# A change to a kernel

A Trainium2 kernel in Tile. Each change is traced through the code before it is run; then its result is given, and at the end why.

## The inputs

From the reference program:

~~~python
D_MODEL = 2048
BATCH = 1
SEQ = 256
DEPTH = 1
HEAD_DIM = 128
N_HEADS_DSA = 8
N_HEADS_MOBA = 8
KV_LATENT = 256
IDX_HEADS = 16
IDX_DIM = 64
DSA_TOPK_MAX = 256
MOBA_BLOCK = 256
MOBA_TOPK_MAX = 3
N_MEM = 256
N_HEADS_MEM = 4
D_FF = -(-8 * D_MODEL // (3 * 256)) * 256
ATTN_Q_BLOCK = 128
MOBA_Q_BLOCK = 64
DSA_WIDTH = N_HEADS_DSA * HEAD_DIM
MOBA_WIDTH = N_HEADS_MOBA * HEAD_DIM
MEM_WIDTH = N_HEADS_MEM * HEAD_DIM
SPLIT_SIZES = (DSA_WIDTH, KV_LATENT, IDX_HEADS * IDX_DIM, IDX_DIM, IDX_HEADS,
               MOBA_WIDTH, MOBA_WIDTH, MOBA_WIDTH, D_MODEL, D_MODEL)
IN_WIDTH = sum(SPLIT_SIZES)
ALPHA = (2.0 * DEPTH) ** 0.25
BETA = (8.0 * DEPTH) ** -0.25
LN_EPS = 1e-5
CHUNK = 64
Q_BLOCK = 128
N_HEADS = 4
BRANCH_W = N_HEADS * HEAD_DIM
N_BRANCH = 3
LEFT_CHUNKS = 8
BAND = (LEFT_CHUNKS + 1) * CHUNK
MAX_REL = 128
N_REL = 2 * MAX_REL + 1
QKVG_COLS = N_BRANCH * 4 * BRANCH_W
IN_COLS = QKVG_COLS + N_HEADS + N_BRANCH * D_MODEL
EPS = 1e-6
NEG = -1e30
def setup_inputs(seed=0):
    out = dict(first_inputs(seed))
    for name, value in second_inputs(seed + 1).items():
        if name != "x":
            out[name + "_2"] = value
    return out
def setup_inputs(seed=0):
    import zlib
    import numpy as np
    out = dict(_drawn_inputs(seed))
    spreads = {}
    factors = {'b_gate': 8.0,
     'kv_norm_g': 8.0,
     'idx_k_norm_g': 8.0,
     'idx_k_norm_b': 8.0,
     'norm_g_2': 7.067,
     'b_f_2': 64.0,
     'b_gate_2': 8.0,
     'qk_norm_g_2': 8.0}
    for name, (base, spread) in spreads.items():
        noise = np.random.default_rng([zlib.crc32(name.encode()), seed]).standard_normal(out[name].shape)
        drawn = base * np.exp(spread * noise) if base else spread * noise
        out[name] = __import__('jax').numpy.asarray(drawn.astype(out[name].dtype))
    for name, factor in factors.items():
        out[name] = (out[name] * factor).astype(out[name].dtype)
    return out
~~~

## The kernel

This version passes the check below. Parts that the changes do not touch are left out, as marked.

~~~python
import numpy as np
from contextlib import ExitStack
import concourse.bass as bass
import concourse.tile as tile
from concourse import mybir
from concourse.masks import make_identity
F32 = mybir.dt.float32
F32R = mybir.dt.float32r
AF = mybir.ActivationFunctionType
OP = mybir.AluOpType
AX = mybir.AxisListType
PSUM = bass.MemoryType.PSUM
S = 256
D = 2048
D_FF = 5632
ALPHA = 2.0 ** 0.25
LN_EPS = 1e-5
EPS = 1e-6
NEG = -1e30
FLOOR = -3.0e38
TAKEN = -3.3e38
SCALE = 128.0 ** -0.5
N_U = 25
N_W = 6
N_R = 6
TAIL = 8
HEAD = 8
V_CUT = 2
PLAN = (0, 3, 1, 4, 2, 5, 6, 7)
FAST = (0, 1, 2)
FFN_GROUPS = ((0, 3), (3, 6), (6, 9), (9, 11))
C_QD, C_KV, C_QI, C_KI, C_WI, C_QM, C_KM, C_VM, C_GA, C_GB = (
    0, 1024, 1280, 2304, 2368, 2384, 3408, 4432, 5456, 7504)
def build(ctx, tc, nc, a):
    def pool(name, bufs, space=None):
        return ctx.enter_context(tc.tile_pool(name=name, bufs=bufs, **({"space": space} if space else {})))
    const = pool("const", 1)
    units = pool("units", N_U)
    raws = pool("raws", N_R)
    his = pool("his", N_W)
    los = pool("los", N_W)
    tmps = pool("tmps", 6)
    bbs = pool("bbs", 3)
    smalls = pool("smalls", 24)
    stat = pool("stat", 4)
    hi1s = pool("hi1s", 2)
    lo1s = pool("lo1s", 2)
    ps_g = pool("ps_g", 4, PSUM)
    ps_m = pool("ps_m", 4, PSUM)
    def unit(shape, dtype=F32, name="u"):
        return units.tile(shape, dtype, name=name, tag="u")
    def tmp(shape, name="tmp"):
        return tmps.tile(shape, F32, name=name, tag="tmp")
    def small(shape, name="sm"):
        return smalls.tile(shape, F32, name=name, tag="sm")
    def tok(tt):
        return slice(tt * 128, (tt + 1) * 128)
    ident = const.tile([128, 128], F32, name="ident")
    make_identity(nc, ident)
    eps5 = const.tile([128, 1], F32, name="eps5")
    nc.vector.memset(eps5, LN_EPS)
    eps6 = const.tile([128, 1], F32, name="eps6")
    nc.vector.memset(eps6, EPS)
    dist1 = const.tile([128, 256], F32, name="dist1")
    nc.gpsimd.iota(dist1, pattern=[[1, 256]], base=-128, channel_multiplier=-1,
                   allow_small_or_imprecise_dtypes=True)
    dist = [dist1[:, 128:], dist1]
    def later(name, fill, strictly=0, tt=1):
        m = const.tile([128, 128 * (tt + 1)], F32, name=name)
        nc.gpsimd.memset(m, 0.0)
        nc.gpsimd.affine_select(out=m, in_=m, compare_op=OP.is_ge, fill=fill, base=128 * tt - strictly,
                                pattern=[[-1, 128 * (tt + 1)]], channel_multiplier=1)
        return m
    c1, s1 = later("causal", NEG), later("strict", NEG, 1)
    causal, strict = [c1[:, 128:], c1], [s1[:, 128:], s1]
    def bcast_load(t, row_ap, n):
        nc.gpsimd.dma_start(t, bass.AP(tensor=row_ap.tensor, offset=row_ap.offset, ap=[[0, 128], [1, n]]))
    def bias_tile(row_ap):
        t = bbs.tile([128, 512], F32, name="bb", tag="bb")
        bcast_load(t, row_ap, 512)
        return t
    def split(src, hi, lo):
        nc.scalar.copy(hi, src)
        nc.vector.tensor_sub(lo, src, hi.bitcast(F32))
    def load_w(chunk_ap, kn, n, pieces=1):
        parts = []
        for k0 in range(0, kn, 2):
            raw = raws.tile([128, 2, n], F32, name="raw", tag="raw")
            for i in range(pieces):
                q = slice(2 * i // pieces, 2 * (i + 1) // pieces)
                nc.sync.dma_start(raw[:, q, :], chunk_ap[:, k0 + q.start:k0 + q.stop, :])
            hi = his.tile([128, 2, n], F32R, name="hi", tag="hi")
            lo = los.tile([128, 2, n], F32R, name="lo", tag="lo")
# ... lines 94 to 98 left out
    def mm3(ps, act, w, tt, first, last):
        ah, al = act
        wh, wl = w
        nc.tensor.matmul(ps, ah[:, tok(tt)], wh, start=first, stop=False)
        nc.tensor.matmul(ps, ah[:, tok(tt)], wl, start=False, stop=False)
        nc.tensor.matmul(ps, al[:, tok(tt)], wh, start=False, stop=last)
    def gemm_panels(panels, n=512, head=0, tail=0):
        items = [(p, k) for p, (_, acts, _) in enumerate(panels) for k in range(len(acts))]
        cut = len(items) - tail
        groups = ([items[:head]] if head else []) + [[i] for i in items[head:cut]] + ([items[cut:]] if tail else [])
        pss, w = {}, {}
        for g in groups:
            for p, k in g:
                if (p, k) not in w:
                    ap = panels[p][0]
                    for i, part in enumerate(load_w(ap[k // 4].rearrange("p (k n) -> p k n", n=n), 4, n)):
                        w[p, k + i] = part
            for tt in range(2):
                for p, k in g:
                    _, acts, evac = panels[p]
                    if tt == 0 and (p, k) == (0, 4):
                        flush()
                    if (p, tt) not in pss:
                        pss[p, tt] = ps_g.tile([128, 512], F32, name="ps_g", tag="ps_g")[:, :n]
                    last = k == len(acts) - 1
                    mm3(pss[p, tt], acts[k], w[p, k], tt, k == 0, last)
                    if tt and k % 2:
                        spare()
                    if last:
                        evac(tt, pss[p, tt])
    def gemm(w_ap, acts, evac, n=512, **kw):
        gemm_panels([(w_ap, acts, evac)], n, **kw)
    def sums_of(pr, q):
        full = tmps.tile([128, 2, 256], F32, name="sfull", tag="tmp")
        nc.vector.tensor_add(full, pr[0][:, 2 * q:2 * q + 2, :].bitcast(F32), pr[1][:, 2 * q:2 * q + 2, :].bitcast(F32))
        z = tmps.tile([128, 4, 128], F32, name="ssum", tag="tmp")
        a11, a21 = full[:, 0, tok(0)], full[:, 0, tok(1)]
        a12, a22 = full[:, 1, tok(0)], full[:, 1, tok(1)]
        nc.vector.tensor_sub(z[:, 0, :], a21, a22)
        nc.vector.tensor_sub(z[:, 1, :], z[:, 0, :], a11)
        nc.vector.tensor_sub(z[:, 2, :], a11, a21)
        nc.vector.tensor_add(z[:, 3, :], a12, z[:, 1, :])
        u = unit([128, 2, 4, 128], F32R, "sums")
        split(z, u[:, 0], u[:, 1])
        return [(u[:, 0, i, :], u[:, 1, i, :]) for i in range(4)]
    idle_q = []
    def spare(n=1):
        while idle_q and n:
            idle_q.pop(0)()
            n -= 1
    later_q = []
    def flush():
        while later_q:
            later_q.pop(0)()
    def sums_later(sums, prs):
        def one(i):
            sums[i] = sums_of(prs[i // 2], i % 2)
        return [lambda i=i: one(i) for i in FAST]
    def mm3s(ps, act, w, first, last):
        (ah, al), (wh, wl) = act, w
        nc.tensor.matmul(ps, ah, wh, start=first, stop=False)
        nc.tensor.matmul(ps, ah, wl, start=False, stop=False)
        nc.tensor.matmul(ps, al, wh, start=False, stop=last)
    def duo(w0, w1, evacs, acts, sums, plan=PLAN, dest=None):
        n = 512
        aps = [w0, w1]
        P = [[ps_g.tile([128, n], F32, name="ps_g", tag="ps_g") for _ in range(2)] for _ in range(2)]
# ... lines 166 to 170 left out
        N = {}
        def at(i, k, tt):
            h, l = acts[2 * i + k]
            return h[:, tok(tt)], l[:, tok(tt)]
        def block(p, i, k):
            j = 2 * i + k
            return aps[p][j // 4].rearrange("p (k n) -> p k n", n=n)[:, j % 4, :]
        def into(tt, p, act, w):
            used[tt][p] += 1
            mm3s(P[tt][p], act, w, used[tt][p] == 1, used[tt][p] == total[tt][p])
        def raw_tile():
            return raws.tile([128, 2, n], F32, name="raw", tag="raw")
        def two(src):
            h = his.tile([128, 2, n], F32R, name="hi", tag="hi")
            l = los.tile([128, 2, n], F32R, name="lo", tag="lo")
            split(src, h, l)
            return (h[:, 0, :], l[:, 0, :]), (h[:, 1, :], l[:, 1, :])
        def seven(i):
# ... lines 189 to 198 left out
            h = hi1s.tile([128, n], F32R, name="hi1", tag="hi1")
            l = lo1s.tile([128, n], F32R, name="lo1", tag="lo1")
# ... lines 201 to 203 left out
            if not N:
                for m in ("1", "5", "7", "6"):
                    N[m] = ps_m.tile([128, n], F32, name="ps_m", tag="ps_m")
# ... lines 207 to 229 left out
        def combine():
            e = dest or [unit([128, 2, n], F32, "add") for _ in range(2)]
            for tt in range(2):
                for p in range(2):
                    add[tt, p] = e[p][:, tt, :]
            nc.scalar.copy(add[0, 0], N["1"])
            nc.vector.tensor_add(add[1, 0], add[0, 0], N["6"])
            nc.vector.tensor_sub(add[0, 1], N["5"], add[1, 0])
            nc.vector.tensor_add(add[1, 0], add[1, 0], N["7"])
            nc.vector.tensor_sub(add[1, 1], N["5"], add[1, 0])
        def finish(tt, p):
            if add:
                nc.vector.tensor_add(add[tt, p], add[tt, p], P[tt][p])
                evacs[p](tt, add[tt, p])
            else:
                evacs[p](tt, P[tt][p])
        rest, flushed = list(plan), False
        while rest:
            i = rest.pop(0)
            if i in sums:
                seven(i)
                if i == fast[-1]:
                    combine()
                    flush()
                    flushed = True
            elif len(rest) <= 1:
                eight([i] + rest)
                rest = []
            else:
                eight([i])
                if not fast and not flushed:
                    flush()
                    flushed = True
        return
    def acts_of(pairs):
        return [(h[:, i, :], l[:, i, :]) for h, l in pairs for i in range(4)]
    def pair(name):
        return (unit([128, 4, 256], F32R, name + "h"), unit([128, 4, 256], F32R, name + "l"))
    def transpose4(src):
        pt = ps_m.tile([128, 4, 128], F32, name="ps_t", tag="ps_m")
        for i in range(4):
            nc.tensor.transpose(pt[:, i, :], src[:, i * 128:(i + 1) * 128], ident)
        return pt
    def to_pair(src, pr, tt):
        pt = transpose4(src)
        split(pt, pr[0][:, :, tok(tt)], pr[1][:, :, tok(tt)])
    def to_unit(src, u, tt):
        nc.scalar.copy(u[:, :, tok(tt)], transpose4(src))
    def load_T(ap4, c, name, pieces=1, after=None, queue=None):
        u = unit([128, 4, 256], F32, name + "raw")
        src = ap4[c].rearrange("p (k t) -> p k t", t=256)
        pr = pair(name)
        for i in range(pieces):
            q = slice(4 * i // pieces, 4 * (i + 1) // pieces)
            (queue or nc.sync).dma_start(u[:, q, :], src[:, q, :])
            n = max(pieces, 2) // pieces
            for h in range(n):
# ... lines 287 to 291 left out
    def rsqrt(out, var, eps):
        nc.scalar.activation(out, var, AF.Sqrt, bias=eps)
        nc.vector.reciprocal(out, out)
    def scores(q, k, tt, w):
        ps = ps_m.tile([128, 2, 256], F32, name="ps_a", tag="ps_m")
        for i in range(2):
            nc.tensor.matmul(ps[:, i, :w], q[i][:, tok(tt)], k[i][:, :w], start=True, stop=True)
        return ps
    def normalise(p, rs):
        r = small([128, 2], "rinv")
        nc.vector.reciprocal(r, rs)
        for i in range(2):
            nc.vector.tensor_scalar(p[:, i, :], p[:, i, :], r[:, i:i + 1], None, op0=OP.mult)
    def softmax(sb, w):
        nm = small([128, 2], "nmax")
        nc.vector.tensor_reduce(nm, sb[:, :, :w], AX.X, OP.max, negate=True)
        rs = small([128, 2], "rsum")
        for i in range(2):
            nc.scalar.activation(sb[:, i, :w], sb[:, i, :w], AF.Exp, bias=nm[:, i:i + 1],
                                 accum_out=rs[:, i:i + 1])
        normalise(sb[:, :, :w], rs)
    def weigh(ps, v, causal_keys=True):
        o = ps_m.tile([128, 2, 256], F32, name="ps_a", tag="ps_m")
        for i in range(2):
            pt = ps_m.tile([128, 4, 128], F32, name="ps_t", tag="ps_m")
# ... lines 317 to 319 left out
            if causal_keys:
                nc.tensor.transpose(pt[:, 2, :], ps[1][:, i, 128:256], ident)
            else:
                nb = 4
                nc.tensor.transpose(pt[:, 2, :], ps[0][:, i, 128:256], ident)
                nc.tensor.transpose(pt[:, 3, :], ps[1][:, i, 128:256], ident)
            pT = tmp([128, 4, 128], "pT")
            nc.scalar.copy(pT[:, :nb, :], pt[:, :nb, :])
            nc.tensor.matmul(o[:, i, :], v(i, 0), pT[:, 0:2, :], start=True, stop=False)
            nc.tensor.matmul(o[:, i, 256 - 128 * (nb - 2):], v(i, 1), pT[:, 2:nb, :], start=False, stop=True)
        return o
    def stream_parts(src, name, panels, first=False, queue=None):
        pss, loaded = {}, {}
        def load(c0, c1):
            for c in range(c0, c1):
                if c not in loaded:
                    loaded[c] = load_T(src, c, name, queue=queue)
        def part(c0, c1):
            for c in range(c0, c1):
                w0 = {}
                def first_w(i):
                    if i % 2 == 0:
                        ap = panels[0][0][c].rearrange("p (k n) -> p k n", n=512)
                        w0[i // 2] = load_w(ap[:, i:i + 2, :], 2, 512, 2)
                lead = first and c == 0
                if lead:
                    loaded[c] = load_T(src, c, name, 4, first_w)
                load(c, c + 1)
                acts = acts_of([loaded[c]])
                if c == 1:
                    flush()
                for p, (w_ap, evac) in enumerate(panels):
                    if c == 0:
                        pss[p] = [ps_g.tile([128, 512], F32, name="ps_g", tag="ps_g") for _ in range(2)]
                    if lead and p == 0:
                        w = w0[0] + w0[1]
                    else:
                        w = load_w(w_ap[c].rearrange("p (k n) -> p k n", n=512), 4, 512)
                    for i in range(4):
                        for tt in range(2):
                            mm3(pss[p][tt], acts[i], w[i], tt, c == 0 and i == 0, c == 3 and i == 3)
                    if c == 3:
                        for tt in range(2):
                            evac(tt, pss[p][tt])
            return [loaded[c] for c in range(c0, c1)]
        part.load = load
        return part
    def stream(src, name, panels, first=False):
        return stream_parts(src, name, panels, first)(0, 4)
    def warm(func, after):
        nc.scalar.activation(small([128, 1], "warm"), after, func, bias=eps5, scale=0.0)
    def into_T(u, sc=None):
        def ev(tt, ps):
            t = tmp([128, 512])
            scaled_copy(t, ps, sc, tt)
            to_unit(t, u, tt)
        return ev
    def scaled_copy(out, ps, sc, tt):
        if sc is None:
            nc.scalar.copy(out, ps)
        else:
            nc.scalar.activation(out, ps, AF.Identity, scale=sc[tt])
    qidxT = [unit([128, 4, 256], F32, "qidxT") for _ in range(2)]
    xT = stream(a["xT"], "xT", [(a["w_qi"][j], into_T(qidxT[j])) for j in range(2)], first=True)
    xA = acts_of(xT)
    norms = unit([128, 384], F32, "norms")
    kvg, kig, kib = norms[:, 0:256], norms[:, 256:320], norms[:, 320:384]
    bcast_load(kvg, a["kv_norm_g"], 256)
    bcast_load(kig, a["idx_k_norm_g"], 64)
    bcast_load(kib, a["idx_k_norm_b"], 64)
    cT = unit([128, 4, 256], F32R, "cT")
    cTh, cTl = cT[:, 0:2, :], cT[:, 2:4, :]
    kidxT = const.tile([128, 256], F32, name="kidxT")
    wsc = [const.tile([128, 16], F32, name=f"wsc{tt}") for tt in range(2)]
    def ev_misc(tt, ps):
        t = tmp([128, 336])
        nc.scalar.copy(t, ps)
        sq = tmp([128, 256], "sq")
        ss = small([128, 1], "ss")
        nc.scalar.activation(sq, t[:, 0:256], AF.Square, accum_out=ss)
        st = small([128, 6], "st6")
        nc.vector.bn_stats(st, t[:, 256:320])
        mv = small([128, 2], "mv")
        nc.vector.bn_aggr(mv, st)
        rs = small([128, 2], "rs2")
        nc.vector.tensor_scalar(rs[:, 0:1], ss, 1.0 / 256, None, op0=OP.mult)
        nc.vector.tensor_copy(rs[:, 1:2], mv[:, 1:2])
        rsqrt(rs, rs, eps5)
        nc.vector.tensor_scalar(wsc[tt], t[:, 320:336], 0.25, None, op0=OP.mult)
        cn = tmp([128, 512], "cn")
        nc.vector.scalar_tensor_tensor(cn[:, 0:256], t[:, 0:256], rs[:, 0:1], kvg, op0=OP.mult, op1=OP.mult)
        kc = tmp([128, 64], "kc")
        nc.vector.scalar_tensor_tensor(kc, t[:, 256:320], mv[:, 0:1], kig, op0=OP.subtract, op1=OP.mult)
        for i in range(2):
            nc.vector.scalar_tensor_tensor(cn[:, 256 + 64 * i:320 + 64 * i], kc, rs[:, 1:2], kib,
                                           op0=OP.mult, op1=OP.add)
        def transposed():
            pt = ps_m.tile([128, 4, 128], F32, name="ps_t", tag="ps_m")
            for i in range(3):
                nc.tensor.transpose(pt[:, i, :], cn[:, i * 128:(i + 1) * 128], ident)
            split(pt[:, 0:2, :], cTh[:, :, tok(tt)], cTl[:, :, tok(tt)])
            nc.scalar.copy(kidxT[:, tok(tt)], pt[:, 2, :])
        later_q.append(transposed)
    gemm(a["w_misc"], xA, ev_misc, n=336)
    def proj_T(w_ap, acts, sc=None, **kw):
        u = unit([128, 4, 256], F32, "projT")
        gemm(w_ap, acts, into_T(u, sc), **kw)
        return u
    def proj_tok(w_ap, acts, sc=None):
        u = unit([128, 2, 512], F32, "projV")
        gemm(w_ap, acts, lambda tt, ps: scaled_copy(u[:, tt, :], ps, sc, tt))
        return u
    kmemT = unit([128, 4, 256], F32, "kmemT")
    stream(a["memT"], "memT", [(a["w_kvm"][0], into_T(kmemT))])
    mdsa = []
    for tt in range(2):
        w = 128 * (tt + 1)
        acc = later(f"score{tt}", FLOOR, tt=tt)
        for bp in range(4):
            for half in range(2):
                pr = slice(64 * half, 64 * half + 64)
                ps = ps_m.tile([128, 2, 256], F32, name="ps_a", tag="ps_m")
                for i in range(2):
                    u = qidxT[bp // 2][pr, (2 * bp + i) % 4, tok(tt)]
                    nc.tensor.matmul(ps[:, i, :w], u, kidxT[pr, :w], start=True, stop=True)
                r = tmp([128, 2, 256], "relu")
                nc.scalar.activation(r[:, :, :w], ps[:, :, :w], AF.Relu, scale=0.125)
                for i in range(2):
                    h = 2 * (2 * bp + i) + half
                    nc.vector.scalar_tensor_tensor(acc, r[:, i, :w], wsc[tt][:, h:h + 1], acc,
                                                   op0=OP.mult, op1=OP.add)
        m8 = small([128, 8], "m8")
        for _ in range(8):
            nc.vector.max(m8, acc)
            nc.vector.match_replace(acc, m8, acc, TAKEN)
        nc.vector.tensor_scalar(acc, acc, -3.2e38, NEG, op0=OP.is_gt, op1=OP.mult)
        nc.vector.tensor_add(acc, acc, causal[tt])
        mdsa.append(acc)
    qdT = [proj_T(a["w_qd"][j], xA) for j in range(2)]
    def load_pairs(ap):
        out = []
        for c in range(2):
            raw = raws.tile([128, 1024], F32, name="raw", tag="raw")
            nc.sync.dma_start(raw, ap[:, c, :])
            hi = his.tile([128, 1024], F32R, name="hi", tag="hi")
            lo = los.tile([128, 1024], F32R, name="lo", tag="lo")
            split(raw, hi, lo)
            out.append((hi, lo))
        return out
    wuk = load_pairs(a["w_ukT"])
    khT = [unit([128, 4, 256], F32, "khT") for _ in range(2)]
    for hp in range(4):
        ps = ps_g.tile([128, 2, 256], F32, name="ps_g", tag="ps_g")
        for i in range(2):
            cols = slice((2 * hp + i) * 128, (2 * hp + i + 1) * 128)
            for c in range(2):
                wh, wl = wuk[c][0][:, cols], wuk[c][1][:, cols]
                nc.tensor.matmul(ps[:, i, :], wh, cTh[:, c, :], start=(c == 0), stop=False)
                nc.tensor.matmul(ps[:, i, :], wh, cTl[:, c, :], start=False, stop=False)
                nc.tensor.matmul(ps[:, i, :], wl, cTh[:, c, :], start=False, stop=(c == 1))
        nc.scalar.copy(khT[hp // 2][:, 2 * (hp % 2):2 * (hp % 2) + 2, :], ps)
    wuv = load_pairs(a["w_uv"])
    vh = [unit([128, 2, 512], F32, "vh") for _ in range(2)]
    for j in range(2):
        for tt in range(2):
            ps = ps_g.tile([128, 512], F32, name="ps_g", tag="ps_g")
            for c in range(2):
                cols = slice(j * 512, (j + 1) * 512)
                mm3(ps, (cTh[:, c, :], cTl[:, c, :]), (wuv[c][0][:, cols], wuv[c][1][:, cols]),
                    tt, c == 0, c == 1)
            nc.scalar.copy(vh[j][:, tt, :], ps)
    def alibi_attention(qT, kT, v, masks):
        out = [pair("o") for _ in range(2)]
        for hp in range(4):
# ... lines 494 to 496 left out
            for tt in range(2):
# ... lines 498 to 506 left out
                softmax(sb, w)
                probs.append(sb)
            def vf(i, sc, hp=hp):
                c = (2 * (hp % 2) + i) * 128
                return v[hp // 2][:, sc, c:c + 128]
            o = weigh(probs, vf)
            pr = out[hp // 2]
            s = slice(2 * (hp % 2), 2 * (hp % 2) + 2)
            split(o, pr[0][:, s, :], pr[1][:, s, :])
        return out
    oa = alibi_attention(qdT, khT, vh, mdsa)
    qmT = [proj_T(a["w_qm"][j], xA) for j in range(2)]
    kmT = [proj_T(a["w_km"][j], xA) for j in range(2)]
    vm = [proj_tok(a["w_vm"][j], xA) for j in range(2)]
    ob = alibi_attention(qmT, kmT, vm, causal)
    def gate_panel(w_ap, acts, row, name, sc=None):
        u = unit([128, 2, 512], F32, name)
        bt = bias_tile(row)
        def ev(tt, ps):
            if sc is None:
                nc.vector.tensor_add(u[:, tt, :], ps, bt)
            else:
                nc.vector.scalar_tensor_tensor(u[:, tt, :], ps, sc[tt], bt, op0=OP.mult, op1=OP.add)
        gemm(w_ap, acts, ev)
        return u
    def gate_pair(w0, w1, acts, sums, rows, sc=None, plan=PLAN):
        us = [unit([128, 2, 512], F32, "gp") for _ in range(2)]
        bts = [bias_tile(r) for r in rows]
        def ev(p):
            def evac(tt, ps):
                if sc is None:
                    nc.vector.tensor_add(us[p][:, tt, :], ps, bts[p])
                else:
                    nc.vector.scalar_tensor_tensor(us[p][:, tt, :], ps, sc[tt], bts[p], op0=OP.mult, op1=OP.add)
            return evac
        duo(w0, w1, (ev(0), ev(1)), acts, sums, plan, us)
        return us
    def cols(row, j):
        return a["b_gate"][0, row, j * 512:(j + 1) * 512]
    ga, xS = {}, {}
    ga[0] = gate_panel(a["w_ga"][0], xA, cols(0, 0), "ga")
    idle_q += sums_later(xS, xT)
    ga[1] = gate_panel(a["w_ga"][1], xA, cols(0, 1), "ga")
    spare(-1)
    gb = {}
    oaA, obA = acts_of(oa), acts_of(ob)
    x = [[unit([128, 1024], F32, "x") for _ in range(2)] for _ in range(2)]
    def xs(tt, j):
        return x[tt][j // 2][:, (j % 2) * 512:(j % 2 + 1) * 512]
    mT = []
    for j in range(4):
        if j == 0:
            gb[0], gb[1] = gate_pair(a["w_gb"][0], a["w_gb"][1], xA, xS, [cols(1, 0), cols(1, 1)])
        if j >= 2:
            ga[j], gb[j] = gate_pair(a["w_ga"][j], a["w_gb"][j], xA, xS, [cols(0, j), cols(1, j)])
        nc.scalar.activation(ga[j], ga[j], AF.Sigmoid)
        nc.scalar.activation(gb[j], gb[j], AF.Sigmoid)
        if j == 3:
            warm(AF.Sqrt, gb[j][:, 1, 511:512])
        gemm(a["w_oa"][j], oaA, lambda tt, ps: nc.vector.tensor_mul(ga[j][:, tt, :], ga[j][:, tt, :], ps))
        pr = pair("mT")
        def ev(tt, ps, j=j, pr=pr):
            nc.vector.tensor_mul(gb[j][:, tt, :], gb[j][:, tt, :], ps)
            nc.vector.tensor_add(gb[j][:, tt, :], gb[j][:, tt, :], ga[j][:, tt, :])
            later_q.append(lambda: to_pair(gb[j][:, tt, :], pr, tt))
        gemm(a["w_ob"][j], obA, ev)
        mT.append(pr)
    for tt in range(2):
        for i in range(2):
            nc.gpsimd.dma_start(x[tt][i], a["x"][0, tok(tt), i * 1024:(i + 1) * 1024])
    stats = {}
    def residual(j, first, last, then=None):
        def ev(tt, ps):
            if first:
                nc.vector.scalar_tensor_tensor(xs(tt, j), xs(tt, j), ALPHA, ps, op0=OP.mult, op1=OP.add)
            else:
                nc.vector.tensor_add(xs(tt, j), xs(tt, j), ps)
            if last:
                if j == 0:
                    stats[tt] = stat.tile([128, 4, 6], F32, name="stats")
                nc.vector.bn_stats(stats[tt][:, j, :], xs(tt, j))
                if j == 3:
                    then(tt)
        return ev
    def columns(name):
        t = const.tile([128, 3, 16], F32, name=name)
        nc.gpsimd.dma_start(t, a[name])
        return t
    lngT, lnbT = columns("lngT"), columns("lnbT")
    def layer_norm_T(g, b, prs, warm_up):
        def ln(tt):
            mv = small([128, 2], "mv")
            nc.vector.bn_aggr(mv, stats[tt])
            rs = small([128, 1], "rs1")
            nc.scalar.activation(rs, mv[:, 1:2], AF.Sqrt, bias=eps5)
            nc.vector.reciprocal(rs, rs)
            if tt and warm_up is not None:
                warm(warm_up, rs)
            for j in range(4):
                nc.vector.tensor_scalar(xs(tt, j), xs(tt, j), mv[:, 0:1], rs, op0=OP.subtract, op1=OP.mult)
                pt = transpose4(xs(tt, j))
                y = tmp([128, 4, 128], "lnT")
                for i in range(4):
                    k = 4 * j + i
                    nc.scalar.activation(y[:, i, :], pt[:, i, :], AF.Identity, scale=g[:, k:k + 1], bias=b[:, k:k + 1])
                hi, lo = [p[:, :, tok(tt)] for p in prs[j]]
                nc.vector.tensor_copy(hi, y)
                nc.vector.tensor_sub(lo, y, hi.bitcast(F32))
        return ln
    def ln_affine(i, then=None):
        b = {}
        def piece(j, tt):
            if tt == 0:
                b[j] = [bias_tile(a[nm][0, i, j * 512:(j + 1) * 512]) for nm in ("ln_g", "ln_b")]
            nc.vector.tensor_mul(xs(tt, j), xs(tt, j), b[j][0])
            nc.vector.tensor_add(xs(tt, j), xs(tt, j), b[j][1])
            if then:
                then(tt, j)
        return [lambda j=j, tt=tt: piece(j, tt) for j in range(4) for tt in range(2)]
    mA = acts_of(mT)
    vmem = unit([128, 2, 512], F32, "vmem")
    v_part = stream_parts(a["memT"], "memT", [(a["w_kvm"][1], lambda tt, ps: nc.scalar.copy(vmem[:, tt, :], ps))],
                          queue=nc.gpsimd)
    v_part.load(0, V_CUT)
    x1T = [pair("x1T") for _ in range(4)]
    ln = layer_norm_T(lngT[:, 0, :], lnbT[:, 0, :], x1T, AF.Exp)
    gemm_panels([(a["w_out"][j], mA, residual(j, True, True, ln)) for j in range(4)], tail=TAIL)
    v_part.load(V_CUT, 4)
    v_part(0, V_CUT)
    qmemT = proj_T(a["w_qmem"][0], acts_of(x1T), head=HEAD)
    probs = {}
    for hp in range(2):
        for tt in range(2):
            ps = scores([qmemT[:, 2 * hp + i, :] for i in range(2)],
                        [kmemT[:, 2 * hp + i, :] for i in range(2)], tt, 256)
            nm = small([128, 2], "nmax")
            nc.vector.tensor_reduce(nm, ps, AX.X, OP.max, negate=True)
            nc.vector.tensor_scalar(nm, nm, SCALE, None, op0=OP.mult)
            rs = small([128, 2], "rsum")
            sb = tmp([128, 2, 256], "prob")
            for i in range(2):
                nc.scalar.activation(sb[:, i, :], ps[:, i, :], AF.Exp, bias=nm[:, i:i + 1], scale=SCALE,
                                     accum_out=rs[:, i:i + 1])
            normalise(sb, rs)
            probs[hp, tt] = sb
    warm(AF.Sqrt, rs[:, 1:2])
    v_part(V_CUT, 4)
    idle_q += ln_affine(0)
    spare(-1)
    omem = pair("omem")
    for hp in range(2):
        o = weigh([probs[hp, tt] for tt in range(2)],
                  lambda i, sc: vmem[:, sc, (2 * hp + i) * 128:(2 * hp + i + 1) * 128], causal_keys=False)
        s = slice(2 * hp, 2 * hp + 2)
        split(o, omem[0][:, s, :], omem[1][:, s, :])
    oA = acts_of([omem])
    x2T = [pair("x2T") for _ in range(4)]
    ln = layer_norm_T(lngT[:, 1, :], lnbT[:, 1, :], x2T, AF.Silu)
    gemm_panels([(a["w_omem"][j], oA, residual(j, True, True, ln)) for j in range(4)], tail=TAIL)
    x2A = acts_of(x2T)
    hT = {}
    x2S = {}
    def ffn_in(j):
        sg = {}
        def ev_g(tt, ps):
            sg[tt] = tmp([128, 512], "sg")
            nc.scalar.activation(sg[tt], ps, AF.Silu)
            if j == 10 and tt:
                warm(AF.Sqrt, sg[tt][:, 511:512])
        hT[j] = pair("hT")
        def ev_u(tt, ps):
            nc.vector.tensor_mul(sg[tt], sg[tt], ps)
            later_q.append(lambda: to_pair(sg[tt], hT[j], tt))
        if j == 0:
            idle_q.extend(sums_later(x2S, x2T) + ln_affine(1))
            gemm(a["w_fi"][0], x2A, ev_g, head=HEAD)
            gemm(a["w_fi"][1], x2A, ev_u)
            spare(-1)
        else:
            duo(a["w_fi"][2 * j], a["w_fi"][2 * j + 1], (ev_g, ev_u), x2A, x2S, PLAN)
    g3 = const.tile([128, 2, 16], F32, name="g3")
    ngT = const.tile([128, 16], F32, name="ngT")
    nc.gpsimd.dma_start(ngT, a["ngT"])
    nc.vector.tensor_mul(g3[:, 0, :], lngT[:, 2, :], ngT)
    nc.vector.tensor_mul(g3[:, 1, :], lnbT[:, 2, :], ngT)
    groups = [range(j0, j1) for j0, j1 in FFN_GROUPS]
    for gi, g in enumerate(groups):
# ... lines 694 to 699 left out
        flush()
        acts = acts_of([hT[q] for q in g])
        if last:
            hnT = [pair("hnT") for _ in range(4)]
            ln = layer_norm_T(g3[:, 0, :], g3[:, 1, :], hnT, None)
        gemm_panels([(a[f"w_fo{gi}"][j], acts, residual(j, gi == 0, last, ln)) for j in range(4)], tail=TAIL if last else 0)
    hA = acts_of(hnT)
    qkg = const.tile([128, 4], F32, name="qkg")
    nc.gpsimd.dma_start(qkg, a["qkgT"])
    bf = const.tile([4, 1], F32, name="bf")
    nc.gpsimd.dma_start(bf, a["b_f_2"].rearrange("o h -> h o"))
    first = []
    ss3 = [small([128, 4], "ss4") for _ in range(2)]
    def sum_squares(tt, j):
        t = tmp([128, 512], "sq")
        nc.scalar.activation(t, xs(tt, j), AF.Square, accum_out=ss3[tt][:, j:j + 1])
    idle_q += ln_affine(2, sum_squares)
    gemm(a["w_qkvg"][0, 3], hA, lambda tt, ps: first.append(ps), head=HEAD)
    spare(-1)
    x_kept = nc.dram_tensor("x_kept", (2, 2, 128, 1024), F32, kind="Internal").ap()
    for tt in range(2):
        for i in range(2):
            nc.gpsimd.dma_start(x_kept[tt, i], x[tt][i])
    r3 = []
    for tt in range(2):
        r = const.tile([128, 1], F32, name=f"r3{tt}")
        nc.vector.tensor_reduce(r, ss3[tt], AX.X, OP.add)
        nc.vector.tensor_scalar(r, r, 1.0 / D, None, op0=OP.mult)
        rsqrt(r, r, eps6)
        r3.append(r)
    sgT = []
    for n in range(3):
        u = unit([128, 4, 256], F32, "sgT")
        def ev(tt, ps, u=u):
            t = tmp([128, 512])
            scaled_copy(t, ps, r3, tt)
            later_q.append(lambda: nc.scalar.activation(u[:, :, tok(tt)], transpose4(t), AF.Silu))
        if n == 0:
            for tt in range(2):
                ev(tt, first[tt])
        else:
            gemm(a["w_qkvg"][n, 3], hA, ev)
        sgT.append(u)
    fraw = const.tile([128, 16, 4], F32, name="fraw")
    nc.sync.dma_start(fraw, a["w_f"].rearrange("p (k n) -> p k n", n=4))
    fh = const.tile([128, 16, 4], F32R, name="fh")
    fl = const.tile([128, 16, 4], F32R, name="fl")
    split(fraw, fh, fl)
    fa, fb = unit([4, 4, 256], F32, "fa"), unit([4, 4, 256], F32, "fb")
    fz, fe, fu, fl1 = [fa[:, i, :] for i in range(4)]
    fm, r3row = fb[:, 0, :], fb[:, 1, :]
    pick = fb[:, 2:4, :].rearrange("p a (b c) -> p (a b) c", c=128)
    ps = ps_m.tile([4, 256], F32, name="ps_a", tag="ps_m")
    for tt in range(2):
        nc.tensor.matmul(ps[:, tok(tt)], r3[tt].to_broadcast([128, 4]), ident, start=True, stop=True)
    nc.vector.tensor_copy(r3row, ps)
    ps = ps_m.tile([4, 256], F32, name="ps_a", tag="ps_m")
    for k in range(16):
        nc.tensor.matmul(ps, fh[:, k, :], hA[k][0], start=(k == 0), stop=False)
        nc.tensor.matmul(ps, fh[:, k, :], hA[k][1], start=False, stop=False)
        nc.tensor.matmul(ps, fl[:, k, :], hA[k][0], start=False, stop=(k == 15))
    nc.vector.tensor_mul(fz, r3row, ps)
    nc.vector.tensor_scalar(fz, fz, bf, None, op0=OP.add)
    nc.vector.scalar_tensor_tensor(fe, fz, -1.0, fz, op0=OP.mult, op1=OP.min)
    nc.scalar.activation(fe, fe, AF.Exp)
    nc.vector.tensor_scalar(fu, fe, 1.0, None, op0=OP.add)
    nc.scalar.activation(fl1, fu, AF.Ln)
    nc.vector.tensor_scalar(fu, fu, -1.0, None, op0=OP.add)
    nc.vector.tensor_scalar(fm, fu, 0.0, None, op0=OP.is_equal)
    nc.vector.tensor_add(fl1, fl1, fm)
    nc.vector.tensor_add(fu, fu, fm)
# ... lines 771 to 776 left out
    for tt in range(2):
        ps = ps_m.tile([128, 4], F32, name="ps_a", tag="ps_m")
        nc.tensor.transpose(ps, fz[:, tok(tt)], ident[0:4, 0:4])
        c = const.tile([128, 4], F32, name=f"ccol{tt}")
        nc.vector.tensor_copy(c, ps)
        ccol.append(c)
    nc.gpsimd.memset(pick, 1.0)
    nc.gpsimd.affine_select(out=pick, in_=pick, compare_op=OP.is_equal, fill=0.0, base=0,
                            pattern=[[1, 4], [0, 128]], channel_multiplier=-1)
    crow = unit([128, 4, 256], F32, "crow")
    for hp in range(2):
        ps = ps_m.tile([128, 2, 256], F32, name="ps_a", tag="ps_m")
        for i in range(2):
            nc.tensor.matmul(ps[:, i, :], pick[:, 2 * hp + i, :], fz, start=True, stop=True)
        nc.scalar.copy(crow[:, 2 * hp:2 * hp + 2, :], ps)
    def proj_norm_T(w_ap, g):
        u = unit([128, 4, 256], F32, "projN")
        def ev(tt, ps):
            t = tmp([128, 4, 128])
            scaled_copy(t, ps.rearrange("p (h d) -> p h d", d=128), r3, tt)
            sq = tmp([128, 4, 128], "sq")
            nc.scalar.activation(sq, t, AF.Square)
            ss = small([128, 4], "ss4")
            nc.vector.tensor_reduce(ss, sq, AX.X, OP.add)
            nc.vector.tensor_scalar(ss, ss, 1.0 / 128, None, op0=OP.mult)
            rsqrt(ss, ss, eps6)
            nc.vector.tensor_mul(t, t, ss[:, :, None].to_broadcast([128, 4, 128]))
            nc.scalar.activation(u[:, :, tok(tt)], transpose4(t.rearrange("p h d -> p (h d)")),
                                 AF.Identity, scale=qkg[:, g:g + 1])
        gemm(w_ap, hA, ev)
        return u
    ysT = []
    def branch_out(n, hp, o, pr):
        s = slice(2 * hp, 2 * hp + 2)
        t = tmp([128, 2, 256], "ys")
        nc.vector.tensor_mul(t, sgT[n][:, s, :], o)
        split(t, pr[0][:, s, :], pr[1][:, s, :])
    def heads(qT, kT, hp):
        return [qT[:, 2 * hp + i, :] for i in range(2)], [kT[:, 2 * hp + i, :] for i in range(2)]
    qT = proj_norm_T(a["w_qkvg"][0, 0], 0)
    kT = proj_norm_T(a["w_qkvg"][0, 1], 1)
    v = proj_tok(a["w_qkvg"][0, 2], hA, r3)
    ysT.append(pair("ysa"))
    for hp in range(2):
        q, k = heads(qT, kT, hp)
        probs = []
        for tt in range(2):
# ... lines 824 to 832 left out
            softmax(sb, w)
            probs.append(sb)
        o = weigh(probs, lambda i, sc: v[:, sc, (2 * hp + i) * 128:(2 * hp + i + 1) * 128])
        branch_out(0, hp, o, ysT[0])
    rb = [unit([128, 4, 128 * (tt + 1)], F32, f"rb{tt}") for tt in range(2)]
    nc.gpsimd.dma_start(rb[0], a["rel0"])
    nc.gpsimd.dma_start(rb[1], a["rel1"])
    nc.vector.memset(rb[0][0:64, :, 64:128], NEG)
    nc.vector.memset(rb[1][0:64, :, 192:256], NEG)
    qT = proj_norm_T(a["w_qkvg"][1, 0], 2)
    kT = proj_norm_T(a["w_qkvg"][1, 1], 3)
    v1 = proj_tok(a["w_qkvg"][1, 2], hA, r3)
    ysT.append(pair("ysb"))
    for hp in range(2):
        q, k = heads(qT, kT, hp)
        probs = []
        for tt in range(2):
# ... lines 850 to 854 left out
            softmax(sb, w)
            probs.append(sb)
        o = weigh(probs, lambda i, sc: v1[:, sc, (2 * hp + i) * 128:(2 * hp + i + 1) * 128])
        branch_out(1, hp, o, ysT[1])
# ... lines 859 to 864 left out
    for tt in range(2):
# ... lines 866 to 875 left out
    for tt in range(2):
# ... lines 877 to 885 left out
    def gate2(n, j):
        return gate_panel(a["w_g2"][n, j], hA, a["b_gate_2"][0, n * D + j * 512:n * D + (j + 1) * 512], "g2", r3)
    def gate2_pair(n0, j0, n1, j1):
        return gate_pair(a["w_g2"][n0, j0], a["w_g2"][n1, j1], hA, hS,
                         [a["b_gate_2"][0, n * D + j * 512:n * D + (j + 1) * 512] for n, j in ((n0, j0), (n1, j1))],
                         r3)
    hS = {}
    early = {0: gate2(0, 0)}
    for tt in range(2):
# ... lines 895 to 900 left out
    def stick_out():
        for hp in range(2):
            o = weigh([zt[tt][:, 2 * hp:2 * hp + 2, :] for tt in range(2)],
                      lambda i, sc: v2[:, sc, (2 * hp + i) * 128:(2 * hp + i + 1) * 128])
            branch_out(2, hp, o, ysT[2])
    later_q.append(stick_out)
    mT2 = []
    for j in range(4):
        pr = pair("mT2")
        acc = None
# ... lines 911 to 916 left out
        for n in range(3):
            if n not in g:
                g[n] = gate2(n, j)
            nc.scalar.activation(g[n], g[n], AF.Sigmoid)
            def ev(tt, ps, g=g[n], n=n, prev=acc, pr=pr):
                nc.vector.tensor_mul(g[:, tt, :], g[:, tt, :], ps)
                if prev is not None:
                    nc.vector.tensor_add(g[:, tt, :], g[:, tt, :], prev[:, tt, :])
                if n == 2:
                    later_q.append(lambda: to_pair(g[:, tt, :], pr, tt))
# ... lines 927 to 930 left out
    for tt in range(2):
        for i in range(2):
            nc.gpsimd.dma_start(x[tt][i], x_kept[tt, i])
    def ev_out(j):
        def ev(tt, ps):
            nc.vector.tensor_add(xs(tt, j), xs(tt, j), ps)
            nc.sync.dma_start(a["out"][0, tok(tt), j * 512:(j + 1) * 512], xs(tt, j))
        return ev
    gemm_panels([(a["w_out2"][j], acts_of(mT2), ev_out(j)) for j in range(4)], tail=TAIL)
def _panels(w, n=512, kc=4):
    k, m = w.shape
    t = w.reshape(k // (128 * kc), kc, 128, m // n, n)
    return np.ascontiguousarray(t.transpose(3, 0, 2, 1, 4)).reshape(m // n, k // (128 * kc), 128, kc * n)
# ... lines 944 to 948 left out
    for nm, t in (("xT", f["x"]), ("memT", f["mem"])):
# ... lines 950 to 972 left out
    for nm in ("kv_norm_g", "idx_k_norm_g", "idx_k_norm_b", "b_gate", "ln_g", "ln_b", "norm_g_2", "b_f_2", "b_gate_2"):
# ... lines 974 to 989 left out
def kernel(**inputs):
    import concourse.bacc as _bacc
    from concourse.bass_utils import run_bass_kernel_spmd
    arrays = _lay_out(inputs)
    nc = _bacc.Bacc("TRN2", target_bir_lowering=False, num_devices=1)
    a = {k: nc.dram_tensor(k, v.shape, mybir.dt.from_np(v.dtype), kind="ExternalInput").ap()
         for k, v in arrays.items()}
    a["out"] = nc.dram_tensor("out", (1, S, D), F32, kind="ExternalOutput").ap()
    with tile.TileContext(nc) as tc, ExitStack() as ctx:
        build(ctx, tc, nc, a)
    r = run_bass_kernel_spmd(nc, [arrays], core_ids=[0])
    return r.results[0]["out"]
~~~

## The check

Each version is built for the chip and then run in the instruction-level simulator with its race detector on. The run must end, and the outputs must be finite and agree with the reference within bounds. A version can fail by a data race, a semaphore race, a deadlock, NaN or inf, wrong values, a read of memory that it has not written, or a refusal by the build. The simulator fills memory that was never written with NaN and refuses most reads of bytes that still belong to an earlier tile. Tile gives a tile its slot at its first write; tiles of one tag take their slots in the order in which the code first writes them, while other ready work may be reordered; a deadlock over slots is found when the kernel is built.

## Change 1, to the kernel above

~~~diff
--- before.py
+++ after.py
@@ -25,7 +25,7 @@
 N_R = 6
 TAIL = 8
 HEAD = 8
-V_CUT = 2
+M_CUT = 2
 PLAN = (0, 3, 1, 4, 2, 5, 6, 7)
 FAST = (0, 1, 2)
 FFN_GROUPS = ((0, 3), (3, 6), (6, 9), (9, 11))
@@ -40,7 +40,7 @@
     his = pool("his", N_W)
     los = pool("los", N_W)
     tmps = pool("tmps", 6)
-    bbs = pool("bbs", 3)
+    bbs = pool("bbs", 4)
     smalls = pool("smalls", 24)
     stat = pool("stat", 4)
     hi1s = pool("hi1s", 2)
@@ -65,8 +65,9 @@
     nc.gpsimd.iota(dist1, pattern=[[1, 256]], base=-128, channel_multiplier=-1,
                    allow_small_or_imprecise_dtypes=True)
     dist = [dist1[:, 128:], dist1]
-    def later(name, fill, strictly=0, tt=1):
-        m = const.tile([128, 128 * (tt + 1)], F32, name=name)
+    def later(name, fill, strictly=0, tt=1, m=None):
+        if m is None:
+            m = const.tile([128, 128 * (tt + 1)], F32, name=name)
         nc.gpsimd.memset(m, 0.0)
         nc.gpsimd.affine_select(out=m, in_=m, compare_op=OP.is_ge, fill=fill, base=128 * tt - strictly,
                                 pattern=[[-1, 128 * (tt + 1)]], channel_multiplier=1)
@@ -122,7 +123,7 @@
                         pss[p, tt] = ps_g.tile([128, 512], F32, name="ps_g", tag="ps_g")[:, :n]
                     last = k == len(acts) - 1
                     mm3(pss[p, tt], acts[k], w[p, k], tt, k == 0, last)
-                    if tt and k % 2:
+                    if tt and k % 2 and k >= head:
                         spare()
                     if last:
                         evac(tt, pss[p, tt])
@@ -368,11 +369,14 @@
         return stream_parts(src, name, panels, first)(0, 4)
     def warm(func, after):
         nc.scalar.activation(small([128, 1], "warm"), after, func, bias=eps5, scale=0.0)
-    def into_T(u, sc=None):
+    def into_T(u, sc=None, defer=False):
         def ev(tt, ps):
             t = tmp([128, 512])
             scaled_copy(t, ps, sc, tt)
-            to_unit(t, u, tt)
+            if defer:
+                later_q.append(lambda: to_unit(t, u, tt))
+            else:
+                to_unit(t, u, tt)
         return ev
     def scaled_copy(out, ps, sc, tt):
         if sc is None:
@@ -389,7 +393,8 @@
     bcast_load(kib, a["idx_k_norm_b"], 64)
     cT = unit([128, 4, 256], F32R, "cT")
     cTh, cTl = cT[:, 0:2, :], cT[:, 2:4, :]
-    kidxT = const.tile([128, 256], F32, name="kidxT")
+    index = unit([128, 640], F32, "index")
+    kidxT = index[:, 0:256]
     wsc = [const.tile([128, 16], F32, name=f"wsc{tt}") for tt in range(2)]
     def ev_misc(tt, ps):
         t = tmp([128, 336])
@@ -429,12 +434,11 @@
         u = unit([128, 2, 512], F32, "projV")
         gemm(w_ap, acts, lambda tt, ps: scaled_copy(u[:, tt, :], ps, sc, tt))
         return u
-    kmemT = unit([128, 4, 256], F32, "kmemT")
-    stream(a["memT"], "memT", [(a["w_kvm"][0], into_T(kmemT))])
+    qdT = [proj_T(a["w_qd"][0], xA)]
     mdsa = []
     for tt in range(2):
         w = 128 * (tt + 1)
-        acc = later(f"score{tt}", FLOOR, tt=tt)
+        acc = later(f"score{tt}", FLOOR, tt=tt, m=index[:, 256 + 128 * tt:256 + 128 * tt + w])
         for bp in range(4):
             for half in range(2):
                 pr = slice(64 * half, 64 * half + 64)
@@ -455,7 +459,7 @@
         nc.vector.tensor_scalar(acc, acc, -3.2e38, NEG, op0=OP.is_gt, op1=OP.mult)
         nc.vector.tensor_add(acc, acc, causal[tt])
         mdsa.append(acc)
-    qdT = [proj_T(a["w_qd"][j], xA) for j in range(2)]
+    qdT.append(proj_T(a["w_qd"][1], xA))
     def load_pairs(ap):
         out = []
         for c in range(2):
@@ -615,24 +619,26 @@
         return ln
     def ln_affine(i, then=None):
         b = {}
+        def ask(j):
+            b[j] = [bias_tile(a[nm][0, i, j * 512:(j + 1) * 512]) for nm in ("ln_g", "ln_b")]
         def piece(j, tt):
-            if tt == 0:
-                b[j] = [bias_tile(a[nm][0, i, j * 512:(j + 1) * 512]) for nm in ("ln_g", "ln_b")]
+            if tt == 0 and j + 1 < 4:
+                ask(j + 1)
             nc.vector.tensor_mul(xs(tt, j), xs(tt, j), b[j][0])
             nc.vector.tensor_add(xs(tt, j), xs(tt, j), b[j][1])
             if then:
                 then(tt, j)
+        ask(0)
         return [lambda j=j, tt=tt: piece(j, tt) for j in range(4) for tt in range(2)]
     mA = acts_of(mT)
+    kmemT = unit([128, 4, 256], F32, "kmemT")
     vmem = unit([128, 2, 512], F32, "vmem")
-    v_part = stream_parts(a["memT"], "memT", [(a["w_kvm"][1], lambda tt, ps: nc.scalar.copy(vmem[:, tt, :], ps))],
-                          queue=nc.gpsimd)
-    v_part.load(0, V_CUT)
+    k_part = stream_parts(a["memT"], "memT", [(a["w_kvm"][0], into_T(kmemT, defer=True))], queue=nc.gpsimd)
+    k_part.load(0, M_CUT)
     x1T = [pair("x1T") for _ in range(4)]
     ln = layer_norm_T(lngT[:, 0, :], lnbT[:, 0, :], x1T, AF.Exp)
     gemm_panels([(a["w_out"][j], mA, residual(j, True, True, ln)) for j in range(4)], tail=TAIL)
-    v_part.load(V_CUT, 4)
-    v_part(0, V_CUT)
+    memA = acts_of(k_part(0, 4))
     qmemT = proj_T(a["w_qmem"][0], acts_of(x1T), head=HEAD)
     probs = {}
     for hp in range(2):
@@ -650,7 +656,7 @@
             normalise(sb, rs)
             probs[hp, tt] = sb
     warm(AF.Sqrt, rs[:, 1:2])
-    v_part(V_CUT, 4)
+    gemm(a["w_kvm"][1], memA, lambda tt, ps: nc.scalar.copy(vmem[:, tt, :], ps))
     idle_q += ln_affine(0)
     spare(-1)
     omem = pair("omem")
~~~

### Trace

1. The hunks in order.
 - `V_CUT` becomes `M_CUT`, still 2.
 - `bbs` goes from 3 to 4 slots of 2048 B.
 - `later` takes an optional destination `m`.
 - `gemm_panels` calls `spare()` only for `k >= head`.
 - `into_T` gains `defer`, which puts `to_unit` on `later_q` and keeps a `tmp` tile and `u`.
 - `kidxT` moves from `const` into a new unit `index` [128,640], columns 0:256.
 - The early `kmemT` stream goes, and `qdT[0]` is projected in its place.
 - The two score tiles become slices of `index`.
 - `qdT[1]` is appended after the scores.
 - `ln_affine` asks for its bias tiles one panel ahead (tag `bb`).
 - `kmemT` is now made by `k_part` around the `w_out` gemm, with `M_CUT` as the early load count.
 - `vmem` comes from a plain gemm over `memA` after the softmax.

2. Names. `V_CUT` had three uses in the printed code (two loads and the part cuts), and all are replaced. `k_part` is used for load and for `(0, 4)`. `memA` is assigned before its gemm. `proj_T` is defined above `qdT = [proj_T(...)]`. `qdT.append` precedes `alibi_attention(qdT, ...)`. Nothing printed is left unbound.

3. Index geometry. For tt=0, w=128 and the slice is `256:384`. For tt=1, w=256 and the slice is `384:640`. These do not overlap each other or `kidxT` at 0:256, and the end equals the tile width. One row takes 2560 B, inside the 4096 B unit slot. GpSimd memset and affine_select write SBUF here, which is legal. `m` is a full [128,w] view, matching the pattern `[[-1, w]]`. VectorE `max` and `match_replace` see a unit-stride row, as before.

4. Who writes `kidxT` before its first read? `ev_misc` queues `transposed` on `later_q`. The flush used to happen in the removed memT stream at c == 1. Now the next gemm is `proj_T(a["w_qd"][0], xA)`. Its items (0,0)..(0,15) reach `tt == 0 and (p, k) == (0, 4)`, where `flush()` runs both closures. That writes all 256 columns of `kidxT`, and `cTh`/`cTl`, before the score matmuls. The two `cn` tmps stay held only until k=4; the gemm's own `into_T` tmps come at k=15. No six-slot problem arises there.

5. Space. `const` loses 1024 (`kidxT`) + 512 + 1024 (scores) = 2560 B. `bbs` gains 2048 B. The total falls by 512 B per partition, and the unit count is unchanged.

6. Unit slots in the DSA phase, of 25: `xT` 8, `cT` 1, `index` 1, `qidxT` 2, `qdT` 2, `khT` 2, `vh` 2, `o` pairs 4. This is 22 even if `qidxT` were still held, which it is not after the scores. `norms` ends with `ev_misc`. `kmemT` no longer occupies a slot here, which pays for `index`. In the MOBA phase `index` is already released: `xT` 8, `oa` 4, `ob` 4, `qmT` 2, `kmT` 2, `vm` 2 = 22.

7. Unit slots around `w_out`. `k_part.load(0, 2)` writes two raws and two pairs, as the old load did. `load_T` is partly left out, but its allocations are printed. When `ln(0)` writes `x1T`, the live set is `x` 4, memory pairs 4, `x1T` 8 and `mT`. With `tail=8` the last group is k=8..15 of panel 3, so only `mT[2]` and `mT[3]` are still needed for tt=1, 4 units. The sum is 20; with all of `mT` it would be 24. Does the tt=1 tail wait on anything behind `x1T`? No, its operands are already resident.

8. `k_part(0, 4)`. Trip c=0 uses loaded[0] and c=1 uses loaded[1]. c=2 writes raw, hi and lo: 16+3 = 19 live. c=3 allocates again: at most 22 if both raws linger. `kmemT` makes 23, but the raws depend only on splits and fall away. The steady count is `x` 4 + `x1T` 8 + memory 8 + `kmemT` 1 = 21; `qmemT` gives 22 and `vmem` 23. Keeping all four pairs therefore fits. `x1T` is released after the qmem gemm in any case.

9. Is `kmemT` filled before `scores` reads it? At c == 3 its evac copies both PSUM tiles into two tmps and queues two `to_unit` closures. Each `ev` call has its own `t` and `tt`, so no late binding occurs. The next gemm is qmem with head=8. Its first group is k=0..7, and tt=0, k=4 runs the flush: four transposes and one copy per half. `kmemT` gets columns tok(0) and tok(1), all four blocks. `scores` comes afterwards in code order, so the read depends on complete writes. The flush at c == 1 inside `k_part` comes before those closures exist, and `mT[3]`'s closures were already flushed in `w_out` at k=4. The queue is not lost or doubled.

10. Tmps and PSUM. The two deferred tmps are released in the flush before qmem's evac takes more. Then the four `prob` tiles are held until `weigh`. The `w_kvm[1]` gemm evacuates with a plain ACT copy, allocating no tmp, and `later_q` and `idle_q` are empty during it. `ps_g` has at most 2 open tiles in `k_part`, 2 in qmem and 2 in kvm[1], each pair released on evacuation; previously v_part's pair stayed open across qmem. The deferred transposes use `ps_m`, separate banks from the open `ps_g` groups, so `start=True` there clears no accumulation bits of theirs; the Trainium skill's PSUM page confines that clear to the bank written.

11. `memA` values. `acts_of` over four pairs gives 16 entries, and the gemm loads `ap[k // 4]` in fours: the same panel layout that `stream_parts` reads through `w_ap[c]`. Accumulation runs `k == 0` to k == 15, so `vmem` is the same sum, finished before the `weigh` that reads it.

12. `ln_affine` by hand. Construction: `ask(0)` writes 2 bb tiles. piece(0,0): `ask(1)`, 4 live. piece(0,1) last-reads b[0]. piece(1,0): `ask(2)` takes b[0]'s slots. piece(2,0): `ask(3)` takes b[1]'s. piece(3,0) asks nothing. The peak is 4 = bufs. The GpSimd-issued loads wait for VectorE reads of older tiles, and those reads wait only for older loads, so there is no cycle. Could outstanding tiles meet `gate_pair`? Each set is drained by `spare(-1)` before any gate bias is requested.

13. `k >= head`. For `w_fi[0]`, head=8: spares at k=9, 11, 13, 15 run 4 of 11 closures (three sums first). `w_fi[1]` has 8 chances for the remaining 7, then `spare(-1)`. The qkvg gemm runs 4 of 8 and drains the rest before `ss3` is reduced and `x` saved. `xS` has head 0 and is unchanged. The `xs` updates still follow the layer-norm reads and precede the next residual.

14. Weighing. `load_T`, `load_w`, `weigh` and `alibi_attention` are partly left out, but no change alters their contract as printed. No fault was found. The riskiest new access is the `kmemT` read in `scores` after the deferred write; it is closed by `if tt == 0 and (p, k) == (0, 4): flush()` in the qmem gemm. Second is slot pressure of the kept memory pairs, at 23 of 25. The forecast is that the version passes.

Verdict before the run: it passes the check (chance of passing: 90 in 100).

### Result

The version passed the check. It also gave the right result on a Trainium2 chip.

## Why change 1 passed

A near version read memory that it had not written, or went out of bounds:

~~~text
RuntimeError: Attempt to read data for sbuf tensor index_491 (id: 80) accessed memory that's uninitialized
~~~

From that version to this one:

~~~diff
--- before.py
+++ after.py
@@ -435,4 +435,5 @@
         gemm(w_ap, acts, lambda tt, ps: scaled_copy(u[:, tt, :], ps, sc, tt))
         return u
+    qdT = [proj_T(a["w_qd"][0], xA)]
     mdsa = []
     for tt in range(2):
@@ -459,5 +460,5 @@
         nc.vector.tensor_add(acc, acc, causal[tt])
         mdsa.append(acc)
-    qdT = [proj_T(a["w_qd"][j], xA) for j in range(2)]
+    qdT.append(proj_T(a["w_qd"][1], xA))
     def load_pairs(ap):
         out = []
~~~

The riskiest place is `kidxT = index[:, 0:256]`. Its only writer is `nc.scalar.copy(kidxT[:, tok(tt)], pt[:, 2, :])` inside `transposed`, which `ev_misc` merely puts on `later_q`. Before the change, the `flush()` at `c == 1` in the early memT stream traced that copy. The change removes the stream. Now `qdT = [proj_T(a["w_qd"][0], xA)]` stands before the score loops, and its gemm reaches `if tt == 0 and (p, k) == (0, 4): flush()`. Both closures are therefore traced before the matmuls read `kidxT[pr, :w]`.

The near version had no gemm between `ev_misc` and the scores; both `w_qd` projections came after them. The simulator reported uninitialised memory in `index_491`. The message names the tensor, not the reader. The likely reader is the score matmul, since `later` fills the score slices of `index` with memset before use.

The deciding rule comes from the code: a queued closure writes nothing until a flush traces it, and tracing order decides which write a read can depend on.

The second deferral, `into_T(kmemT, defer=True)`, is flushed at k=4 of the `w_qmem` gemm, ahead of `scores`.

The trace in hindsight. The forecast was right. Step 4 decided it: the `w_qd` gemm's flush writes all 256 columns of `kidxT` before the scores.

Step 2 is false: "`V_CUT` had three uses in the printed code". There were four: `v_part.load(0, V_CUT)`, `v_part.load(V_CUT, 4)`, `v_part(0, V_CUT)` and `v_part(V_CUT, 4)`. Only one survives, as `M_CUT`.

Step 12 is false: "those reads wait only for older loads". `nc.vector.tensor_mul(xs(tt, j), ...)` overwrites `xs` in place, so it also waits for the layer norm's transposes of `xs`. They are earlier in the code, so no cycle follows.

The result settles the slot doubts of steps 7, 8 and 12, and the `kmemT` order of step 9. The contracts of the partly printed helpers in step 14 rested on left-out lines.

To carry over. When a change removes or moves a gemm or stream whose `flush()` ran queued closures, list what each closure writes and find the next flush; it must be traced before the first read of those bytes.
